# A change to a kernel

A Trainium2 kernel in Tile. Each change is traced through the code before it is run; then its result is given, and at the end why.

## The inputs

From the reference program:

~~~python
D_MODEL = 1024
BATCH = 1
SEQ = 256
DEPTH = 2
HEAD_DIM = 64
MIX_WIDTH = D_MODEL
N_MIXERS = 4
GROUP_WIDTH = MIX_WIDTH // N_MIXERS
DIL_HEADS = GROUP_WIDTH // HEAD_DIM
DIL_PATTERNS = ((128, 1), (512, 4), (2048, 16))
DIL_MAX_WIN = 2048
Q_BLOCK = 128
NSA_HEADS = GROUP_WIDTH // HEAD_DIM
NSA_CMP_LEN = 32
NSA_CMP_STRIDE = 16
NSA_CMP_HIDDEN = 256
NSA_SEL_LEN = 64
NSA_TOPN = 16
NSA_WIN = 512
NSA_BRANCHES = 3
FORCE_BONUS = 1.0e4
GLA_HEADS = 4
GLA_DV = GROUP_WIDTH // GLA_HEADS
GLA_DK = GLA_DV // 2
GLA_RANK = 16
GLA_TAU = 16.0
GLA_CHUNK = 16
S5_GROUP = 16
S5_GROUPS = GROUP_WIDTH // S5_GROUP
S5_STATE = 64
D_FF = 2752
N_EXPERTS = 8
TOP_K = 2
D_FF_EXPERT = 3584
N_SOFTMAX_HEADS = DIL_HEADS + NSA_HEADS
EPS = 1e-6
NEG_INF = -1e30
PROJ_WIDTH = sum(w for _, w in PROJ_LAYOUT)
kernel_name = "hybrid_parallel_mixer_block"
~~~

The reference program's inputs, by name, type and shape:

~~~text
x: float32 [1, 256, 1024]
norm1_g: float32 [2, 1024]
w_in: float32 [2, 1024, 2460]
dil_qk_g: float32 [2, 2, 64]
nsa_qk_g: float32 [2, 4, 64]
nsa_cmp_pos: float32 [2, 2, 32, 64]
nsa_cmp_w1: float32 [2, 2, 2048, 256]
nsa_cmp_w2: float32 [2, 2, 256, 64]
gla_wa2: float32 [2, 16, 128]
gla_ba: float32 [2, 128]
gla_norm_g: float32 [2, 64]
s5_a_re: float32 [2, 16, 64]
s5_a_im: float32 [2, 16, 64]
s5_b_re: float32 [2, 16, 64, 16]
s5_b_im: float32 [2, 16, 64, 16]
s5_c_re: float32 [2, 16, 16, 64]
s5_c_im: float32 [2, 16, 16, 64]
s5_d: float32 [2, 256]
s5_log_dt: float32 [2, 16]
s5_glu_w: float32 [2, 256, 256]
s5_glu_b: float32 [2, 256]
out_norm_g: float32 [2, 1024]
w_out: float32 [2, 1024, 1024]
norm2_g: float32 [2, 1024]
ffn_w_gate: float32 [1, 1024, 2752]
ffn_w_up: float32 [1, 1024, 2752]
ffn_w_down: float32 [1, 2752, 1024]
moe_router_w: float32 [1, 1024, 8]
moe_router_b: float32 [1, 8]
moe_w_gate: float32 [1, 8, 1024, 3584]
moe_w_up: float32 [1, 8, 1024, 3584]
moe_w_down: float32 [1, 8, 3584, 1024]
~~~

## The kernel

This version passes the check below. Parts that the changes do not touch are left out, as marked.

~~~python
import math
from contextlib import ExitStack
import numpy as np
import concourse.bass as bass
import concourse.tile as tile
from concourse import mybir
F32 = mybir.dt.float32
F32R = mybir.dt.float32r
I32 = mybir.dt.int32
AF = mybir.ActivationFunctionType
ALU = mybir.AluOpType
AX = mybir.AxisListType
E = mybir.EngineType
P = 128
D = 1024
# ... lines 16 to 20 left out
NE = 8
# ... lines 22 to 35 left out
TWO_PI = 2.0 * math.pi
PI_A = 6.28125
PI_B = 0.0019350051879882812
# ... lines 39 to 42 left out
PI_C = TWO_PI - PI_A - PI_B
# ... lines 44 to 47 left out
               ("gla_k", 128), ("gla_v", 256), ("gla_a", 16), ("gla_r", 256), ("s5_u", 256)):
    OFF[_n] = (_o, _w)
    _o += _w
PAR = {}
_o = 0
for _n, _w in (("on", 8), ("dqg", 1), ("dkg", 2), ("nqg", 1), ("kcg", 2), ("ksw", 1),
               ("pos", 32), ("w2k", 256), ("w2v", 128), ("wa2", 128), ("gng", 64), ("s5d", 2),
               ("gw", 512), ("gb", 2), ("br", 256), ("bi", 256), ("cr", 256), ("ci", 256)):
    PAR[_n] = (_o, _w)
    _o += _w
PARW = _o
CST = {}
_o = 0
for _n, _w in (("id", 128), ("o256", 128), ("b64", 128), ("sl", 32), ("hm", 4), ("h2", 2), ("du", 256)):
# ... lines 62 to 69 stand in the diff
CAW = 2304
def _constants():
    c = np.zeros((P, CSTW), np.float32)
    def put(n, v):
        o, w = CST[n]
        c[:, o:o + w] = np.asarray(v, np.float32).reshape(P, w)
    p = np.arange(P)
    put("id", np.eye(P))
    put("o256", np.full((P, P), 1.0 / 256))
    put("b64", (p[:, None] // 64 == p[None, :] // 64) / 64.0)
    put("hm", p[:, None] // 32 == np.arange(4)[None, :])
    put("sl", (p[:, None] % 32 == np.arange(32)[None, :] % 16) & (np.arange(32)[None, :] % 16 < 15)
        & (p[:, None] // 64 == np.arange(32)[None, :] // 16))
    put("h2", p[:, None] // 64 == np.arange(2)[None, :])
    put("du", np.concatenate([p[:, None] == (p % 64 + 64 * i)[None, :] for i in range(2)], 1))
    e = np.arange(8)
    cm = np.zeros((P, CMW), np.float32)
# ... lines 87 to 92 stand in the diff
    t, tp = p[:, None], p[None, :]
    for l in range(7):
        w = 1 << l
        mid = tp // (2 * w) * (2 * w) + w
        sec = tp % (2 * w) >= w
        M[:, l] = np.where(sec, (mid <= t) & (t <= tp), (tp < t) & (t < mid))
        i2 = np.arange(64)[None, :]
        i = i2 // w * 2 * w + w + i2 % w
        mk[:, l] = (t // (2 * w) == i // (2 * w)) & (t % (2 * w) < w)
    M[:, 8] = M[:, 6]
    M[:, 7] = t > tp
    M[:, 9] = t <= tp
    g[:, :1280] = M.reshape(P, -1)
    g[:, 1280:] = mk.reshape(P, -1)
    a = np.zeros((P, CAW), np.float32)
    d = 128 + p[:, None] - np.arange(256)[None, :]
    mult = (d <= 128).astype(np.float64) + (d % 4 == 0) + (d % 16 == 0)
    ok = (d >= 0) & (mult > 0)
    lnm = np.log(np.where(ok, mult, 1.0))
# ... lines 112 to 115 left out
    sl = (2.0 ** (-2.0 * np.arange(4) - 1))[None, None, :, None]
    dist = tt - (cc * 16 + 31)
    val = (dist >= 0) & (cc < 15) & (sl > 0)
    a[:, 0:1024] = bd.reshape(P, -1)
    a[:, 1024:2048] = bn.reshape(P, -1)
    a[:, 2048:2176] = np.where(val, -sl * dist, NEGB).reshape(P, -1)
    a[:, 2176:2304] = val.reshape(P, -1)
    return c, g, a, cm
def _layout(inp):
# ... lines 125 to 127 left out
    r["cst"], r["cg"], r["ca"], r["cm"] = _constants()
    L = NL
    par = np.zeros((L, P, PARW), np.float32)
    def put(n, l, v, rows=slice(None)):
# ... lines 132 to 135 left out
    for l in range(L):
# ... lines 137 to 148 left out
        put("pos", l, f["nsa_cmp_pos"][l].reshape(2, 16, P).transpose(2, 0, 1))
# ... lines 150 to 152 left out
        put("wa2", l, f["gla_wa2"][l], slice(0, 16))
        put("wa2", l, f["gla_ba"][l][None], slice(64, 65))
# ... lines 155 to 176 left out
    def cols(l, *names):
        out = []
        for n in names:
            if isinstance(n, int):
                out.append(np.zeros((D, n), np.float32))
            else:
                o, w = OFF[n]
                out.append(f["w_in"][l][:, o:o + w])
# ... lines 185 to 208 left out
    for g in range(FFG):
        a, b = 256 * g, min(256 * g + 256, D_FF)
        for i, k in enumerate(("ffn_w_gate", "ffn_w_up")):
# ... lines 212 to 220 left out
    moe = np.empty((NE, 7, 6, P, 2048), np.float32)
    for i, k in enumerate(("moe_w_gate", "moe_w_up")):
        w = f[k][0].reshape(NE, 2, 4, P, 7, 512)
        moe[:, :, 2 * i:2 * i + 2] = w.transpose(0, 4, 1, 3, 2, 5).reshape(NE, 7, 2, P, 2048)
    w = f["moe_w_down"][0].reshape(NE, 7, 2, 2, P, D)
    moe[:, :, 4:6] = w.transpose(0, 1, 2, 4, 3, 5).reshape(NE, 7, 2, P, 2048)
    r["moe"] = moe
# ... lines 228 to 230 left out
class Build:
# ... lines 232 to 239 left out
    def mm(self, out, lhsT, rhs, start, stop):
        self.nc.tensor.matmul(out, lhsT, rhs, start=start, stop=stop, skip_group_check=True)
    def weights(self, cx, name, ring, hl, keep=0):
        self.ring, self.nhl, self.iraw, self.ihl, self.keep = ring, hl, 0, 0, keep
        if ring.strip("w"):
            self.wx = cx.enter_context(self.tc.tile_pool(name=name, bufs=1, side="right", reuse_waits="tile"))
    def load(self, src, cuts=1, halves=2):
        ring = self.ring
        c = ring[self.iraw % len(ring)]
        t = (self.wp if c == "w" else self.wx).tile([P, 2048], F32, name="raw", tag="raw" + c, bufs=ring.count(c))
        for c in range(cuts):
            s = slice(2048 // cuts * c, 2048 // cuts * (c + 1))
            s = slice(s.start, min(s.stop, 1024 * halves))
            i = self.nc.sync.dma_start(t[:, s], src[:, s])
            if self.iraw < self.keep:
                self.tc.keep_in_program_order(i)
        self.iraw += 1
        return [t[:, 1024 * i:1024 * i + 1024] for i in range(halves)]
    def split(self, raw, g=None, tail=None, start=1, key=None, place=None):
        out = []
        for j, r in enumerate(raw):
            eng = g[j] if type(g) is tuple else g
            if key is not None and LO[self.l][2 * key + j] == "g":
                eng = self.nc.gpsimd
            if place and j == 0:
                hi, lo = place
                r = r.rearrange("p (a b) -> p a b", a=8)
            else:
                i = self.ihl % (HL + self.nhl)
                self.ihl += 1
                pool, n = (self.wx, self.nhl) if i < self.nhl else (self.wp, HL)
                hi = pool.tile([P, 1024], F32R, name="whi", tag="whi", bufs=n)
                lo = pool.tile([P, 1024], F32R, name="wlo", tag="wlo", bufs=n)
            self.last_hi = self.nc.scalar.activation(hi, r, AF.Copy).ins
            def sub(lo=lo, r=r, hi=hi, eng=eng or self.nc.vector):
                self.last_lo = eng.tensor_sub(lo, r, hi.bitcast(F32)).ins
            if tail is not None and j >= start:
                tail.append(sub)
            else:
                sub()
            out.append((hi, lo))
        return out
# ... lines 282 to 289 left out
    def rsqrt(self, pool, out, in_, scale, tag):
        nc = self.nc
        nc.scalar.activation(out, in_, AF.Ln, bias=self.eps, scale=scale)
        nc.scalar.activation(out, out, AF.Exp, scale=-0.5)
    def run(self):
        tc, nc, a = self.tc, self.nc, self.a
        with ExitStack() as ctx:
            self.cp = ctx.enter_context(tc.tile_pool(name="cp", bufs=1))
# ... lines 298 to 303 left out
            self.wp = ctx.enter_context(tc.tile_pool(name="wp", bufs=1, reuse_waits="tile"))
            with tc.tile_pool(name="tabp", bufs=1, reuse_waits="tile") as self.tabp:
                s5p = self.tabp.tile([P, 72], F32, name="s5p")
                nc.scalar.dma_start(s5p, a["s5p"])
                for T in range(2):
                    for h in range(2):
                        c = slice(512 * h, 512 * h + 512)
# ... lines 311 to 326 left out
            self.moe()
    def poly8(self, pool, x, coef, f, n):
        g = self.nc.vector
        bc = lambda t, m: t[:, None, :].to_broadcast([P, m, n])
# ... lines 331 to 335 left out
        ev, od = (coef[:, 4 * f * i:4 * f * i + 4 * f, None].to_broadcast([P, 4 * f, n]) for i in range(2))
# ... lines 337 to 347 left out
    def reduce_(self, pool, x, n, inv, parts):
        g = self.nc.vector
        k, r, t = (pool.tile([P, n], F32, name=f"rd{i}", tag=f"rd{i}") for i in range(3))
        g.tensor_scalar(k, x, inv, MAGIC, op0=ALU.mult, op1=ALU.add)
        g.tensor_scalar(k, k, -MAGIC, None, op0=ALU.add)
        for c in parts:
            g.tensor_scalar(t, k, -c, None, op0=ALU.mult)
# ... lines 355 to 357 left out
    def exp_acc(self, out, in_, pool, n, coef):
        g = self.nc.vector
        x = pool.tile([P, n], F32, name="eax", tag="eax")
        ti = pool.tile([P, n], I32, name="eai", tag="eai")
# ... lines 362 to 364 left out
        g.tensor_scalar(k, k, 127.0, 8388608.0, op0=ALU.add, op1=ALU.mult)
        g.tensor_copy(ti, k)
        g.tensor_mul(out, q[:, 0], ti.bitcast(F32))
    def s5_setup(self, s5p):
# ... lines 369 to 375 left out
        with tc.tile_pool(name="s5t", bufs=1, side="right") as sp:
# ... lines 377 to 387 left out
            _, r = self.reduce_(sp, th, n, 1.0 / TWO_PI, (PI_A, PI_B, PI_C))
# ... lines 389 to 449 left out
    def norm_T(self, pool, gain, hi, lo, tags, first=None):
# ... lines 451 to 455 left out
        half = [slice(512 * h, 512 * h + 512) for h in range(2)]
        with self.tc.manual_schedule(engines={E.Activation, E.DVE}):
# ... lines 458 to 463 left out
        for T in range(2):
# ... lines 465 to 478 left out
        for kp in range(4):
# ... lines 480 to 492 left out
        self.last = (i1.ins, self.last_lo if first else i2.ins)
    def after(self):
        cx = ExitStack()
# ... lines 496 to 500 left out
        for _ in range(n):
            self.mm(t, w, x, True, True)
    def layer(self, l):
        tc, nc, a = self.tc, self.nc, self.a
        with ExitStack() as lx:
            self.weights(lx, f"wl{l}", "w" * RAW, 0)
            hp = lx.enter_context(tc.tile_pool(name=f"hp{l}", bufs=2, reuse_waits="tile"))
            lp = lx.enter_context(tc.tile_pool(name=f"lp{l}", bufs=1, reuse_waits="tile"))
# ... lines 509 to 512 left out
            self.pp = lx.enter_context(tc.tile_pool(name=f"pp{l}", bufs=1, space=bass.MemoryType.PSUM, reuse_waits="tile"))
            self.mixers(l, hp, lp)
    def ps(self, tag, shape, name):
        return self.pp.tile(shape, F32, name=name, tag=tag, bufs=self.psb[tag])
    def groups_T(self, hT, groups, tail=False):
        hi, lo = hT
        late = []
# ... lines 520 to 539 left out
        for j, W in enumerate(W2):
            self.groups_T(self.hT, [(W, p[:, j], True)])
        return p
    def mixers(self, l, hp, lp):
        tc, nc, a = self.tc, self.nc, self.a
        self.l = l
        hi = hp.tile([P, 8, S], F32R, name="hhi", tag="hT")
        lo = hp.tile([P, 8, S], F32R, name="hlo", tag="hT")
# ... lines 548 to 552 left out
        with tc.tile_pool(name=f"np{l}", bufs=1, reuse_waits="tile") as npool:
            if l == 0:
                ones = npool.tile([P, P], mybir.dt.bfloat16, name="ones")
# ... lines 556 to 558 left out
        self.hT = (hi, lo)
        with ExitStack() as mx:
            ap, sp, gp = (mx.enter_context(tc.tile_pool(name=f"{n}{l}", bufs=1, reuse_waits="tile"))
# ... lines 562 to 565 left out
            for ch in ORDER[l]:
                if ch == " ":
                    continue
                if ch == "M":
                    self.mh = hp.tile([P, 8, S], F32R, name="mhi", tag="hT")
# ... lines 571 to 582 left out
    def wout(self, l, m):
        ws = [c for c in ORDER[l] if c in "0123"]
        W = self.split(self.load(self.a["wout"][l, m]), key=10 + m)
        first, last = m == int(ws[0]), m == int(ws[-1])
        for T in range(2):
            s = slice(T * P, T * P + P)
            for h in range(2):
                po = self.acc[2 * T + h]
                c = slice(512 * h, 512 * h + 512)
                for kk in range(2):
                    k = 2 * m + kk
                    wh, wl = W[kk]
# ... lines 595 to 609 left out
    def p_kc(self):
# ... lines 611 to 619 left out
        pc = self.ps("a", [P, 2, S], "w_cmp")
# ... lines 621 to 624 left out
        pos = self.par_("pos").rearrange("p (a j) -> p a j", a=2)
# ... lines 626 to 663 left out
    def p_gv(self):
        nc, r, lp, win = self.nc, self.r, self.lp, self.a["win"][self.l]
        hi, lo = self.hT
# ... lines 667 to 680 left out
        for T in range(2):
            nc.scalar.activation(gv[:, T], pv[T], AF.Copy)
        yield
    def p_gr(self):
        nc, r, gp, win = self.nc, self.r, self.gp, self.a["win"][self.l]
        hi, lo = self.hT
        p = self.ps("w", [P, 2, S], "w_gr")
        for jj, (wh, wl) in enumerate(self.split(self.load(win[9]), key=9)):
# ... lines 689 to 704 left out
        for T in range(2):
            nc.scalar.activation(sq[:, T], y[:, T], AF.Square, accum_out=ss[:, T:T + 1])
        self.rsqrt(ap, rs, ss, 1.0 / S, "xr")
        for T in range(2):
# ... lines 709 to 740 left out
        nc.scalar.activation(out, out, AF.Exp, scale=-1.0)
# ... lines 742 to 825 left out
    def m_gla(self):
# ... lines 827 to 832 left out
        M = cg[:, 0:1280].rearrange("p (l t) -> p l t", l=10)
# ... lines 834 to 839 left out
        for T in range(2):
# ... lines 841 to 852 left out
        for T in range(2):
            self.mm(dp[:, T], qk[:, T * P:T * P + P], self.cst_("hm"), True, True)
        ds = gp.tile([P, 2, 4], F32, name="gds")
        v.tensor_copy(ds, dp)
        idb = self.cst_("id")[:, None, :].to_broadcast([P, 4, P])
        for T in range(2):
            g.tensor_mul(ST[:, T], idb, ds[:, T, :, None].to_broadcast([P, 4, P]))
        yield
        for lp in range(4):
# ... lines 862 to 865 left out
            E = gp.tile([P, 2, S], F32, name="gE")
# ... lines 867 to 900 left out
        for h in range(4):
            hh = slice(64 * h, 64 * h + 64)
# ... lines 903 to 908 left out
        v.tensor_reduce(ss, sq, axis=AX.X, op=ALU.add)
# ... lines 910 to 933 left out
    def m_dil(self):
        nc, ap, ca, r = self.nc, self.ap, self.r["ca"], self.r
        v, g = nc.vector, nc.gpsimd
        idn = self.cst_("id")
# ... lines 938 to 964 left out
        pt = ap.tile([P, 4, P], F32, name="pt", bufs=2)
# ... lines 966 to 970 left out
        for tl in range(2):
# ... lines 972 to 980 left out
            pt = ap.tile([P, 2, 2, P], F32, name="pt", bufs=2)
            nc.scalar.activation(pt, t, AF.Copy)
            for pr in range(2):
                h = 2 * tl + pr
                c = slice(256 + 64 * h, 256 + 64 * h + 64)
                for k in range(2):
                    self.mm(op[:, 4 + h], pt[:, pr, k], gv[:, k, c], k == 0, k == 1)
# ... lines 988 to 991 left out
        v.tensor_mul(y.rearrange("p t (h d) -> p (t h) d", d=64), op, rc[:, :, None].to_broadcast([P, 8, 64]))
# ... lines 993 to 996 left out
    def m_nsa(self):
        nc, ap, r = self.nc, self.ap, self.r
        v, g = nc.vector, nc.gpsimd
        idn = self.cst_("id")
# ... lines 1001 to 1004 left out
        v.scalar_tensor_tensor(flat(qn), flat(nq), self.par_("nqg"), rr, op0=ALU.mult, op1=ALU.mult)
# ... lines 1006 to 1010 left out
        nc.scalar.activation(nvT, nk[:, 1], AF.Copy)
        rr = self.qknorm(nk[:, 0])
        kn = ap.tile([P, S], F32, name="nkn")
        v.scalar_tensor_tensor(kn, nk[:, 0], self.par_("ksw"), rr, op0=ALU.mult, op1=ALU.mult)
        nv = self.lp.tile([P, 2, P], F32, name="nv")
        t = self.ps("t", [P, 2, P], "nvt")
        for T in range(2):
            nc.tensor.transpose(t[:, T], nvT[:, T * P:T * P + P], idn)
        nc.scalar.activation(nv, t, AF.Copy)
# ... lines 1020 to 1023 left out
        for pr in range(2):
            v.tensor_scalar(kz[:, pr], kd, self.cst_("h2")[:, pr:pr + 1], None, op0=ALU.mult)
# ... lines 1026 to 1030 left out
        for tl in range(2):
# ... lines 1032 to 1035 left out
            for pr in range(2):
                for br in range(2):
                    i = 4 * tl + 2 * pr + br
                    self.softmax_seg(p0[:, pr, br], s0[:, pr, br], bn[:, 2 * tl + pr, P:S], nm[:, i:i + 1], den[:, i:i + 1])
                    nc.tensor.transpose(t[:, pr, br], p0[:, pr, br], idn)
            pt = ap.tile([P, 2, 2, P], F32, name="pt", bufs=2)
            nc.scalar.activation(pt, t, AF.Copy)
            for pr in range(2):
                for br in range(2):
                    self.mm(op[:, 4 * tl + 2 * pr + br], pt[:, pr, br], nv[:, 0, 64 * br:64 * br + 64], True, True)
            yield
        nc.scalar.activation(osb[:, 0], op, AF.Copy)
        op = self.ps("o", [P, 8, 64], "no1")
        for h in range(4):
# ... lines 1050 to 1054 left out
            for br in range(2):
                i = 8 + 2 * h + br
                self.softmax_seg(p1[:, br], s1[:, br], bn[:, h, :], nm[:, i:i + 1], den[:, i:i + 1])
                for k in range(2):
                    nc.tensor.transpose(t[:, br, k], p1[:, br, k * P:k * P + P], idn)
            pt = ap.tile([P, 2, 2, P], F32, name="pt", bufs=2)
            nc.scalar.activation(pt, t, AF.Copy)
            for br in range(2):
                for k in range(2):
                    self.mm(op[:, 2 * h + br], pt[:, br, k], nv[:, k, 64 * br:64 * br + 64], k == 0, k == 1)
            if h < 3:
                yield
        nc.scalar.activation(osb[:, 1], op, AF.Copy)
        yield
    def m_cmp(self):
        nc, ap, r = self.nc, self.ap, self.r
        v, g = nc.vector, nc.gpsimd
        idn = self.cst_("id")
        blk = r["blk"]
        hid = self.ps("o", [P, S], "chid")
        for j in range(2):
            raws = [self.load(self.a["cw1"][self.l, i, j]) for i in range(2)]
# ... lines 1077 to 1084 left out
        nc.scalar.activation(hr, hid, AF.Copy)
        hp = self.ps("t", [P, 2, 32], "chT")
        for k in range(2):
            self.mm(hp[:, k], hr[:, k * P:k * P + P], self.cst_("sl"), True, True)
        hT = ap.tile([P, 2, 32], F32, name="chT")
# ... lines 1090 to 1092 left out
        self.gelu(hT, hy, [P, 2, 32])
        hV = ap.tile([P, 2, 4, 32], F32, name="chV")
        g.memset(hV, 0.0)
        g.tensor_copy(hV[:, :, :, 0:16], hT[:, :, None, 16:32].to_broadcast([P, 2, 4, 16]))
# ... lines 1097 to 1099 left out
        for k in range(2):
            self.mm(kc, w2k[:, k], hT[:, k, 0:16], k == 0, k == 1)
# ... lines 1102 to 1111 left out
        for pr in range(2):
            v.scalar_tensor_tensor(kcz[:, pr], kcs, kg[:, pr:pr + 1], rr, op0=ALU.mult, op1=ALU.mult)
# ... lines 1114 to 1118 left out
        for h in range(4):
            v.tensor_scalar(vb[:, h], vc, hm[:, h:h + 1], None, op0=ALU.mult)
# ... lines 1121 to 1125 left out
        for T in range(2):
            nc.tensor.transpose(gt[:, T, 0:12], ag[32:44, T * P:T * P + P], idn[32:44, 32:44])
        ga = ap.tile([P, 2, 12], F32, name="nga")
        nc.scalar.activation(ga, gt[:, :, 0:12], AF.Exp, scale=-1.0)
        v.tensor_scalar(ga, ga, 1.0, 1e37, op0=ALU.add, op1=ALU.min)
# ... lines 1131 to 1133 left out
        for T in range(2):
# ... lines 1135 to 1138 left out
        v.scalar_tensor_tensor(cp, csv, 0.125, cb, op0=ALU.mult, op1=ALU.add)
        cm = ap.tile([P, 8], F32, name="ncm")
        v.tensor_reduce(cm, cp, axis=AX.X, op=ALU.max)
        v.tensor_sub(cp, cp, cm[:, :, None].to_broadcast([P, 8, 16]))
        nc.scalar.activation(cp, cp, AF.Exp)
        v.tensor_reduce(cm, cp, axis=AX.X, op=ALU.add)
        v.reciprocal(cm, cm)
        v.tensor_mul(cm.rearrange("p (t h) -> p t h", t=2), cm.rearrange("p (t h) -> p t h", t=2), gav[:, :, :, 0])
# ... lines 1147 to 1149 left out
        v.tensor_mul(cpp[:, :, 0:16], cp, cm[:, :, None].to_broadcast([P, 8, 16]))
        t = self.ps("t", [P, 2, P], "nct")
        for T in range(2):
            nc.tensor.transpose(t[:, T], cpp[:, 4 * T:4 * T + 4].rearrange("p a b -> p (a b)"), idn)
# ... lines 1154 to 1156 left out
        for T in range(2):
            self.mm(oc[:, T], cpt[:, T], vb.rearrange("p h d -> p (h d)"), True, True)
        y = self.sp.tile([P, 2, S], F32, name="ny", tag="s5cc")
        nc.scalar.activation(y, oc, AF.Copy)
# ... lines 1161 to 1167 left out
        g.tensor_mul(ov, ov, rc[:, :, None].to_broadcast([P, 16, 64]))
# ... lines 1169 to 1177 left out
    def ffn(self, l):
        tc, nc, a = self.tc, self.nc, self.a
        v = nc.vector
        with ExitStack() as cx:
            fp = cx.enter_context(tc.tile_pool(name="fp", bufs=2, reuse_waits="tile"))
            self.weights(cx, "fw", "w" * RAW + "x" * 3, 2)
            self.ihl = 1
            self.psb = {"w": 4, "y": 4}
            self.pp = cx.enter_context(tc.tile_pool(name="fpp", bufs=1, space=bass.MemoryType.PSUM, reuse_waits="tile"))
            hi = fp.tile([P, 8, S], F32R, name="fhi", bufs=1)
            lo = fp.tile([P, 8, S], F32R, name="flo", bufs=1)
            pre = self.split(self.load(a["ffn"][0, 0]))
            with tc.tile_pool(name="fnp", bufs=1, reuse_waits="tile") as npool:
                self.norm_T(npool, self.gn[:, 2 * l + 1], hi, lo, "yyyy")
            hT = (hi, lo)
            y = [[self.ps("y", [P, 512], f"fy{T}{h}") for h in range(2)] for T in range(2)]
            def gateup(g):
                with self.after():
                    Wg = self.split(self.load(a["ffn"][g, 0])) if g else pre
                    Wu = self.split(self.load(a["ffn"][g, 1], 1, 2 if g < FFG - 1 else 1))
                hs = []
                ps = [self.ps("w", [P, 2, S], "fgu") for _ in range(2)]
                if g == 0:
                    for i, W in enumerate((Wg, Wu)):
                        self.groups_T(hT, [(W[j], ps[j][:, i], True) for j in range(2)])
                for j in range(2):
                    p = ps[j]
                    if g:
                        for i, W in enumerate((Wg, Wu)):
                            if j < len(W):
                                self.groups_T(hT, [(W[j], p[:, i], True)])
                    n = P if j < len(Wu) else P // 2
                    s = fp.tile([P, S], F32, name="fs")[:n]
                    self.silu = nc.scalar.activation(s, p[:n, 0], AF.Silu).ins
                    v.tensor_mul(s, s, p[:, 1] if n == P else p[n:, 0])
                    hh = fp.tile([P, S], F32R, name="fhh", bufs=4)[:n]
                    hl = fp.tile([P, S], F32R, name="fhl", bufs=4)[:n]
                    nc.scalar.activation(hh, s, AF.Copy)
                    v.tensor_sub(hl, s, hh.bitcast(F32))
                    hs.append((hh, hl))
                return hs
            def down(g, hs):
                W = self.split(self.load(a["ffn"][g, 2]))
                tiles = [(j, T) for j in range(2) for T in range(2)]
                if g == FFG - 1:
                    tiles.sort(key=lambda q: q[1])
                for j, T in tiles:
                    hh, hl = hs[j]
                    wh, wl = (w[:hh.shape[0]] for w in W[j])
                    s = slice(T * P, T * P + P)
                    for h in range(2):
                        c = slice(512 * h, 512 * h + 512)
                        f, e = g == 0 and j == 0, g == FFG - 1 and j == 1
                        self.mm(y[T][h], hh[:, s], wh[:, c], f, False)
                        self.mm(y[T][h], hh[:, s], wl[:, c], False, False)
                        self.mm(y[T][h], hl[:, s], wh[:, c], False, e)
# ... lines 1234 to 1243 left out
            for T in range(2):
                for h in range(2):
                    c = slice(512 * h, 512 * h + 512)
                    v.tensor_add(self.x[:, T, c], self.x[:, T, c], y[T][h])
            self.dump(f"xf{l}", self.x)
    def route(self, mo, then):
        tc, nc, a = self.tc, self.nc, self.a
        v, g = nc.vector, nc.gpsimd
        idn = self.cst_("id")
        xh = self.kp.tile([P, 2, D], F32R, name="xh")
        xl = self.kp.tile([P, 2, D], F32R, name="xl")
        self.g2 = g2 = self.gn[:, 3]
        M = lambda shape, name: mo.tile([P] + shape, F32, name=name)
        cm, rw, rb = self.cm, self.rw, self.rb
# ... lines 1258 to 1267 stand in the diff
        g.tensor_mul(rwg, rw, g2[:, :, None].to_broadcast([P, 8, 8]))
        with tc.tile_pool(name="rt", bufs=1, reuse_waits="tile") as rp:
            xT = rp.tile([P, 8, 2, P], F32, name="rxT")
            xn = rp.tile([P, 2, D], F32, name="rxn")
            ps = [[self.ps(n, [P, 4, P], "rtr") for _ in range(2)] for n in "wc"]
            t = self.ps("t", [P, 2, 8, 8], "rlg")
            square = lambda T: nc.scalar.activation(xn[:, T], self.x[:, T], AF.Square, accum_out=ss[:, T:T + 1])
            root = lambda T: self.rsqrt(mo, rs[:, T:T + 1], ss[:, T:T + 1], 1.0 / D, "nr")
            def turned(T):
                for k in range(8):
                    nc.tensor.transpose(ps[T][k // 4][:, k % 4], self.x[:, T, k * P:k * P + P], idn)
                nc.scalar.activation(xT[:, 0:4, T], ps[T][0], AF.Copy)
                v.tensor_copy(xT[:, 4:8, T], ps[T][1])
            then(0, (g, v), None)
            square(0)
            root(0)
            turned(0)
            square(1)
            turned(1)
            root(1)
            for T in range(2):
                for k in range(8):
                    self.mm(t[:, T], xT[:, k, T], rwg[:, k, None].to_broadcast([P, 8, 8]), k == 0, k == 7)
            self.warm(xT[:, 0, 1], xT[:, 0, 1], 10)
            for T in range(2):
                v.tensor_scalar(xn[:, T], self.x[:, T], rs[:, T:T + 1], None, op0=ALU.mult)
                nc.scalar.activation(xh[:, T], xn[:, T], AF.Copy)
                g.tensor_sub(xl[:, T], xn[:, T], xh[:, T].bitcast(F32))
            for T in range(2):
                v.scalar_tensor_tensor(lg[:, T], t[:, T, 0], rs[:, T:T + 1], rb, op0=ALU.mult, op1=ALU.add)
            tail = []
            then(1, (g, v), tail)
            self.dump("lg", lg)
            lr = lg[:, :, None, :].to_broadcast([P, 2, 8, 8])
            lc = lg[:, :, :, None].to_broadcast([P, 2, 8, 8])
            G, Q = (rp.tile([P, 2, 8, 8], F32, name=n) for n in ("rG", "rQ"))
            v.tensor_tensor(G, lr, lc, op=ALU.is_gt)
            v.tensor_tensor(Q, lr, lc, op=ALU.is_ge)
            lt = cm[:, 0:64].rearrange("p (e f) -> p e f", e=8)[:, None].to_broadcast([P, 2, 8, 8])
            v.copy_predicated(G, lt.bitcast(I32), Q)
            v.tensor_reduce(rank, G, axis=AX.X, op=ALU.add)
        v.tensor_scalar(sel, rank, 1.5, None, op0=ALU.is_lt)
        m, w = M([2, 2], "rm"), M([2, 2], "rwt")
        pp_ = self.ps("t", [P, 2, 8], "rpos")
        tri = cm[:, 192:320]
        self.mm(pp_, tri, sel, True, False)
        self.mm(pp_[:, 1], ones, sel[:, 0], False, True)
        v.tensor_scalar(ii[:, 0], rank, 0.5, None, op0=ALU.is_lt)
        v.tensor_sub(ii[:, 1], sel, ii[:, 0])
# ... lines 1317 to 1350 stand in the diff
    def experts(self):
        tc, nc, a = self.tc, self.nc, self.a
        v, g = nc.vector, nc.gpsimd
        idn = self.cst_("id")
        with ExitStack() as cx:
            ip = cx.enter_context(tc.tile_pool(name="ip", bufs=1, side="right", reuse_waits="tile"))
            self.weights(cx, "mw", "wwabcdefghiwww", 1, 14)
            raws = [self.load(a["moe"][0, 0, i]) for i in range(2)]
            self.rb = ip.tile([P, 8], F32, name="rb")
            self.cm = ip.tile([P, CMW], F32, name="cm")
            self.rw = ip.tile([P, 8, 8], F32, name="rw")
            for t, src in ((self.rw, a["rw"].rearrange("p (k e) -> p k e", k=8)), (self.rb, a["rb"]), (self.cm, a["cm"])):
                tc.keep_in_program_order(nc.sync.dma_start(t, src))
            mo = cx.enter_context(tc.tile_pool(name="mo", bufs=1, reuse_waits="tile"))
            self.psb = {"w": 3, "y": 2, "t": 1, "c": 2}
            self.pp = cx.enter_context(tc.tile_pool(name="mpp", bufs=1, space=bass.MemoryType.PSUM, reuse_waits="tile"))
            pre = []
            cx.enter_context(tc.manual_schedule(engines={E.Activation, E.DVE, E.Pool}))
            def then(i, eng, tail):
                pre.insert(0, self.split(raws[i], eng, tail, 0))
# ... lines 1371 to 1418 stand in the diff
                    p = self.ps("w", [P, 512], f"mgu{w}")
                    for hf in range(2):
                        W = get(e, c, 2 * w + hf)
                        for kk in range(4):
                            k = 4 * hf + kk
# ... lines 1424 to 1456 stand in the diff
                        j = 2 * i + jj
# ... lines 1458 to 1466 stand in the diff
                def out():
                    for hf in range(2):
                        yh, yl = rows(e, hf)
                        q = y[hf].rearrange("p (a b) -> p a b", a=4)
                        nc.scalar.activation(yh, q, AF.Copy)
                        v.tensor_sub(yl, q, yh.bitcast(F32))
                late.append(out)
            def combine(e, DT, T, hf):
                yh, yl = rows(e, hf)
                p = self.ps("c", [P, 512], "mco")
                q = p.rearrange("p (a b) -> p a b", a=4)
                self.mm(q, DT[:, T], yh, True, False)
                self.mm(q, DT[:, T], yl, False, True)
                c = slice(512 * hf, 512 * hf + 512)
                late.append(lambda: v.scalar_tensor_tensor(
                    self.x[:, T, c], p, comb[:, T, e:e + 1], self.x[:, T, c], op0=ALU.mult, op1=ALU.add))
                return c
            def flush():
# ... lines 1485 to 1523 stand in the diff
            flush()
            for hf in range(2):
                for T in range(2):
                    c = combine(pe, DT[pe], T, hf)
                    flush()
                    (nc.scalar if T else nc.sync).dma_start(self.out[:, T, c], self.x[:, T, c])
        return xh, xl
    def overflow(self, xh, xl):
        tc, nc, a = self.tc, self.nc, self.a
        v = nc.vector
        idn = self.cst_("id")
        n = nc.values_load(self.ovf[0:1, 0:1], min_val=0, max_val=P)
        with tc.If(n > 0), ExitStack() as cx:
            op = cx.enter_context(tc.tile_pool(name="ovp", bufs=1))
            dp = cx.enter_context(tc.tile_pool(name="ovd", bufs=1, space=bass.MemoryType.DRAM))
            self.psb = {"w": 2, "t": 1, "y": 4}
            self.pp = cx.enter_context(tc.tile_pool(name="ovps", bufs=1, space=bass.MemoryType.PSUM))
            cd = dp.tile([NE, P, 2], F32, name="ocd")
            cwt = op.tile([P, 8, 2], F32, name="ocwt")
            v.tensor_copy(cwt, self.cw2.rearrange("p t e -> p e t"))
            nc.sync.dma_start(cd.rearrange("e p t -> p e t"), cwt)
            xn = op.tile([P, 2, D], F32, name="oxn")
            v.tensor_add(xn, xh.bitcast(F32), xl.bitcast(F32))
            hT = op.tile([P, 8, S], F32, name="ohT")
            for k in range(8):
                t = self.ps("t", [P, 2, P], "otr")
                for T in range(2):
                    nc.tensor.transpose(t[:, T], xn[:, T, k * P:k * P + P], idn)
                v.tensor_scalar(hT[:, k], t.rearrange("p a b -> p (a b)"), self.g2[:, k:k + 1], None, op0=ALU.mult)
            with tc.For_i(0, NE, 1) as e:
                cw = op.tile([P, 2], F32, name="ocw")
                nc.sync.dma_start(cw, cd[bass.ds(e, 1)].rearrange("o p t -> p (o t)"))
                y = [[self.ps("y", [P, 512], f"oy{T}{h}") for h in range(2)] for T in range(2)]
                for c in range(7):
                    ws = []
                    for i in range(6):
                        w = op.tile([P, 2048], F32, name=f"ow{i}")
                        nc.sync.dma_start(w, a["moe"][bass.ds(e, 1), c, i].rearrange("o p f -> p (o f)"))
                        ws.append(w)
                    for j in range(4):
                        p = self.ps("w", [P, 2, S], "ogu")
                        for i in range(2):
                            for k in range(8):
                                o = 512 * (k % 4) + P * j
                                self.mm(p[:, i], ws[2 * i + k // 4][:, o:o + P], hT[:, k], k == 0, k == 7)
                        h = op.tile([P, S], F32, name="oh", bufs=2)
                        nc.scalar.activation(h, p[:, 0], AF.Silu)
                        v.tensor_mul(h, h, p[:, 1])
                        for T in range(2):
                            for hf in range(2):
                                o = 1024 * (j % 2) + 512 * hf
                                self.mm(y[T][hf], h[:, T * P:T * P + P], ws[4 + j // 2][:, o:o + 512],
                                        c == 0 and j == 0, c == 6 and j == 3)
                for T in range(2):
                    for hf in range(2):
                        c = slice(512 * hf, 512 * hf + 512)
                        v.scalar_tensor_tensor(self.x[:, T, c], y[T][hf], cw[:, T:T + 1], self.x[:, T, c],
                                               op0=ALU.mult, op1=ALU.add)
            nc.sync.dma_start(self.out, self.x)
_INS = ["x", "gn", "cst", "cg", "ca", "cm", "par", "s5p", "win", "wout", "cw1", "ffn", "moe", "rw", "rb"]
# ... lines 1584 to 1597 left out
~~~

## The check

Each version is built for the chip and then run in the instruction-level simulator with its race detector on. The run must end, and the outputs must be finite and agree with the reference within bounds. A version can fail by a data race, a semaphore race, a deadlock, NaN or inf, wrong values, a read of memory that it has not written, or a refusal by the build. The simulator fills memory that was never written with NaN and refuses most reads of bytes that still belong to an earlier tile. Tile gives a tile its slot at its first write; tiles of one tag take their slots in the order in which the code first writes them, while other ready work may be reordered; a deadlock over slots is found when the kernel is built. The race detector takes semaphore waits and drains, with what follows from them, as order. Queue order serves between TensorE's matmuls and transposes, except in the row-tile case below; on another engine it does not order a compute instruction's write after an earlier compute instruction's read, whatever the distance. It also counts as data races, when nothing orders them, two engines on one PSUM bank and 32-partition quadrant, reads included; two matmuls from different row tiles of one tiling mode into one bank and quadrant; and two Pool instructions in which different Q7 cores both read or both write the same 16 partitions, the cores being counted from each operand's start partition. A wait on an engine's compute instruction covers its earlier compute instructions. Most reads of SBUF or PSUM bytes last written under another tensor's name are refused, padding included.

## Change 1, to the kernel above

~~~diff
--- before.py
+++ after.py
@@ -62,8 +62,9 @@
     CST[_n] = (_o, _w)
     _o += _w
 CSTW = _o
-CM = {"lt": (0, 64), "iota": (64, 128), "tri": (192, 128)}
-CMW = 320
+CM = {"lt": (0, 64), "iota": (64, 128), "tri": (192, 128), "half": (320, 128), "key": (448, 8), "no": (456, 8)}
+CMW = 464
+NHEAVY = 4
 CG = {"M": (0, 1280), "mk": (1280, 448)}
 CGW = 1728
 CA = {"bd": (0, 1024), "bn": (1024, 1024), "cb": (2048, 128), "cv": (2176, 128)}
@@ -87,6 +88,9 @@
     cm[:, 0:64] = (e[None, :] < e[:, None]).reshape(1, 64)
     cm[:, 64:192] = p[None, :] + 1
     cm[:, 192:320] = p[:, None] <= p[None, :]
+    cm[:, 320:448] = p[None, :] % 64 + 1
+    cm[:, 448:456] = 7 - e + 8192 * (e == 0)
+    cm[:, 456:464] = e
     g = np.zeros((P, CGW), np.float32)
     M = np.zeros((P, 10, P), np.float32)
     mk = np.zeros((P, 7, 64), np.float32)
@@ -1258,10 +1262,13 @@
         ones = M([P], "ones")
         g.memset(ones, 1.0)
         Dm = mo.tile([P, 2, 2, P], F32R, name="Dm")
-        comb = M([2, 8], "comb")
+        table = M([5, 8], "rtab")
+        pos, comb = table[:, 0:2], table[:, 2:4]
+        slot = M([5, 8], "rslot")
+        self.order = mo.tile([P, 8], I32, name="rorder")
         self.cw2 = self.kp.tile([P, 2, 8], F32, name="cw2")
         self.ovf = self.kp.tile([P, 1], I32, name="ovf")
-        pos, lg, rank, sel = (M([2, 8], n) for n in ("pos", "rlgs", "rrank", "rsel"))
+        lg, rank, sel = (M([2, 8], n) for n in ("rlgs", "rrank", "rsel"))
         ii, tm = (M([2, 2, 8], n) for n in ("ri", "rtm"))
         ss, rs = M([2], "rss"), M([2], "rrs")
         rwg = M([8, 8], "rwg")
@@ -1317,34 +1324,56 @@
         v.tensor_mul(tm, ii, lg[:, None].to_broadcast([P, 2, 2, 8]))
         v.tensor_reduce(m, tm, axis=AX.X, op=ALU.add)
         v.tensor_mul(pos, pp_, sel)
-        def onehot(e):
+        def onehot(group):
+            c = CM["half" if group[0] >= NHEAVY else "iota"][0]
             for T in range(2):
-                for i in range(2):
-                    v.tensor_scalar(Dm[:, T, i], cm[:, 64:192], pos[:, T, e + i:e + i + 1], None, op0=ALU.is_equal)
+                for i, n in enumerate(group):
+                    q = slot[:, T, n:n + 1] if n else pos[:, T, 0:1]
+                    v.tensor_scalar(Dm[:, T, i], cm[:, c:c + P], q, None, op0=ALU.is_equal)
+        cn, key, erank, cap = (M([8], n) for n in ("rcn", "rkey", "rer", "rcap"))
+        pm = M([8, 8], "rpm")
+        no = cm[:, 456:464]
+        mx = M([1], "rmx")
         def count():
-            cn = self.ps("t", [P, 8], "rcn")
+            q = self.ps("t", [P, 8], "rcn")
             for T in range(2):
-                self.mm(cn, ones, sel[:, T], T == 0, T == 1)
-            v.tensor_reduce(mx, cn, axis=AX.X, op=ALU.max)
-        mx = M([1], "rmx")
+                self.mm(q, ones, sel[:, T], T == 0, T == 1)
+            v.tensor_copy(cn, q)
+        def arrange():
+            pt = self.mp.tile([P, 5, 8, 8], F32, name="rpt", tag="mhl", bufs=1)
+            v.tensor_mul(pt, table[:, :, None, :].to_broadcast([P, 5, 8, 8]), pm[:, None].to_broadcast([P, 5, 8, 8]))
+            v.tensor_reduce(slot, pt, axis=AX.X, op=ALU.add)
         rest = [
+            count,
+            lambda: v.scalar_tensor_tensor(key, cn, 8.0, cm[:, 448:456], op0=ALU.mult, op1=ALU.add),
+            lambda: v.tensor_tensor(pm, key[:, None, :].to_broadcast([P, 8, 8]),
+                                    key[:, :, None].to_broadcast([P, 8, 8]), op=ALU.is_gt),
+            lambda: v.tensor_reduce(erank, pm, axis=AX.X, op=ALU.add),
+            lambda: v.tensor_tensor(pm, erank[:, None, :].to_broadcast([P, 8, 8]),
+                                    no[:, :, None].to_broadcast([P, 8, 8]), op=ALU.is_equal),
             lambda: v.tensor_scalar(w[:, 0], w[:, 1], 1.0, None, op0=ALU.add),
             lambda: v.reciprocal(w[:, 0], w[:, 0]),
             lambda: v.tensor_mul(w[:, 1], w[:, 1], w[:, 0]),
             lambda: v.tensor_mul(ii, ii, w[:, :, :, None].to_broadcast([P, 2, 2, 8])),
             lambda: v.tensor_add(comb, ii[:, 0], ii[:, 1]),
-            count,
-            lambda: v.tensor_scalar(mx, mx, -float(P), 0.0, op0=ALU.add, op1=ALU.max),
+            lambda: v.tensor_copy(table[:, 4], no),
+            arrange,
+            lambda: v.tensor_copy(self.order, slot[:, 4]),
+            lambda: v.tensor_scalar(cap, erank, NHEAVY - 0.5, 64.0, op0=ALU.is_lt, op1=ALU.mult),
+            lambda: v.tensor_scalar(cap, cap, 64.0, None, op0=ALU.add),
+            lambda: v.tensor_tensor(tm[:, 0], pos, cap[:, None, :].to_broadcast([P, 2, 8]), op=ALU.is_gt),
+            lambda: v.tensor_mul(self.cw2, tm[:, 0], comb),
+            lambda: v.tensor_sub(cap, cn, cap),
+            lambda: v.tensor_reduce(mx, cap, axis=AX.X, op=ALU.max),
+            lambda: v.tensor_scalar(mx, mx, 0.0, None, op0=ALU.max),
             lambda: v.tensor_copy(self.ovf, mx),
-            lambda: v.tensor_scalar(tm[:, 0], pos, P + 0.5, None, op0=ALU.is_gt),
-            lambda: v.tensor_mul(self.cw2, tm[:, 0], comb),
         ]
-        onehot(0)
+        onehot((0,))
         v.tensor_sub(w[:, 1], m[:, 1], m[:, 0])
         nc.scalar.activation(w[:, 1], w[:, 1], AF.Exp)
         for f in tail:
             f()
-        return xh, xl, Dm, comb, onehot, rest
+        return xh, xl, Dm, slot[:, 2:4], onehot, rest
     def moe(self):
         with self.tc.tile_pool(name="kp", bufs=1, reuse_waits="tile") as self.kp:
             self.overflow(*self.experts())
@@ -1371,48 +1400,67 @@
                 if i == 0:
                     raws.append(self.load(a["moe"][0, 0, 2]))
             xh, xl, Dm, comb, onehot, rest = self.route(mo, then)
-            mp = cx.enter_context(tc.tile_pool(name="mp", bufs=2, reuse_waits="tile"))
+            mp = self.mp = cx.enter_context(tc.tile_pool(name="mp", bufs=2, reuse_waits="tile"))
             Xh, Xl = (mp.tile([P, 8, 3, P], F32R, name=n, bufs=1) for n in ("Xh", "Xl"))
             def place(e):
                 return (1 + e // 2 % 2) if e % 2 else 0
             late = []
+            reg = {0: 0}
+            def source(e, c, i):
+                if e == 0:
+                    return a["moe"][0, c, i]
+                if e not in reg:
+                    reg[e] = nc.values_load(self.order[0:1, e:e + 1], engines=(E.SP,), min_val=0, max_val=NE - 1,
+                                            skip_runtime_bounds_check_because="it is a rank of eight")
+                return a["moe"][bass.ds(reg[e], 1), c, i].rearrange("o p f -> p (o f)")
             def get(*i):
                 if pre:
                     return pre.pop()
                 if i == (0, 0, 2):
                     W = third + self.split(raws[2][1:])
                 else:
-                    W = self.split(self.load(a["moe"][i], 2 if i == (NE - 1, 6, 5) else 1))
+                    W = self.split(self.load(source(*i), 2 if i == (NE - 1, 6, 5) else 1))
                 flush()
-                if rest and i > (0, 2):
+                if rest and i > (0, 1):
                     rest.pop(0)()
                 return W
-            def gather(e, kp, tag):
-                sl = slice(0, place(e + 1) + 1, place(e + 1))
-                p = self.ps(tag, [P, 2, 2, P], "mgat")
-                for j in range(2):
-                    c = slice((2 * kp + j) * P, (2 * kp + j) * P + P)
+            def gather(group, part, tag):
+                n = len(group)
+                m = 4 // n
+                sl = slice(0, place(group[1]) + 1, place(group[1])) if n > 1 else slice(place(group[0]), place(group[0]) + 1)
+                p = self.ps(tag, [P, m, n, P], "mgat")
+                for j in range(m):
+                    c = slice((m * part + j) * P, (m * part + j) * P + P)
                     for T in range(2):
-                        r = Dm[:, T]
+                        r = Dm[:, T, 0:n]
                         self.mm(p[:, j], xh[:, T, c], r, T == 0, False)
                         self.mm(p[:, j], xl[:, T, c], r, False, T == 1)
+                few = group[0] >= NHEAVY
+                hi, lo = (slice(0, 64), slice(64, P)) if few else (slice(0, P),) * 2
                 def out():
-                    for j in range(2):
-                        k = 2 * kp + j
-                        nc.scalar.activation(Xh[:, k, sl], p[:, j], AF.Copy, scale=self.g2[:, k:k + 1])
-                    for j in range(2):
-                        k = 2 * kp + j
-                        v.scalar_tensor_tensor(Xl[:, k, sl], p[:, j], self.g2[:, k:k + 1], Xh[:, k, sl].bitcast(F32),
-                                               op0=ALU.mult, op1=ALU.subtract)
+                    for j in range(m):
+                        k = m * part + j
+                        nc.scalar.activation(Xh[:, k, sl, hi], p[:, j, :, hi], AF.Copy, scale=self.g2[:, k:k + 1])
+                    for j in range(m):
+                        k = m * part + j
+                        v.scalar_tensor_tensor((Xh if few else Xl)[:, k, sl, lo], p[:, j, :, lo], self.g2[:, k:k + 1],
+                                               Xh[:, k, sl, hi].bitcast(F32), op0=ALU.mult, op1=ALU.subtract)
                 return out
-            def slots(e):
+            def slots(i):
                 t = self.ps("t", [P, 2, P], "mdt")
                 for T in range(2):
-                    nc.tensor.transpose(t[:, T], Dm[:, T, e % 2].bitcast(F32), idn)
+                    nc.tensor.transpose(t[:, T], Dm[:, T, i].bitcast(F32), idn)
                 DT = mp.tile([P, 2, P], F32R, name="DT")
                 late.append(lambda: nc.scalar.activation(DT, t, AF.Copy))
                 return DT
+            def products(out, x, w, first, last):
+                wh, wl = w
+                self.mm(out, x[0], wh, first, False)
+                self.mm(out, x[0], wl, False, last and len(x) == 1)
+                if len(x) > 1:
+                    self.mm(out, x[1], wh, False, last)
             def gateup(e, c, mids):
+                few = e >= NHEAVY
                 j = place(e)
                 ps = []
                 for w in range(2):
@@ -1424,33 +1472,63 @@
                             wh, wl = W[kk // 2]
                             n, o = (4, p.rearrange("p (a b) -> p a b", a=4)) if len(wh.shape) == 3 else (512, p)
                             s = slice(n * (kk % 2), n * (kk % 2) + n)
-                            self.mm(o, Xh[:, k, j], wh[:, s], k == 0, False)
-                            self.mm(o, Xh[:, k, j], wl[:, s], False, False)
-                            self.mm(o, Xl[:, k, j], wh[:, s], False, k == 7)
+                            x = [q[:, k, j] for q in ((Xh,) if few else (Xh, Xl))]
+                            products(o, x, (wh[:, s], wl[:, s]), k == 0, k == 7)
                     ps.append(p)
                     for fn in mids[w]:
                         fn()
-                h = mp.tile([P, 512], F32, name="mh", bufs=1)
+                if few:
+                    gs, us = (mp.tile([P, 512], F32, name=n, tag=t, bufs=1) for n, t in (("mgs", "mh"), ("mus", "mhl")))
+                    def out():
+                        nc.scalar.activation(gs, ps[0], AF.Copy)
+                        nc.scalar.activation(us, ps[1], AF.Copy)
+                    late.append(out)
+                    return gs, us
+                h = mp.tile([P, 512], F32, name="mh", tag="mh", bufs=1)
                 def out():
                     nc.scalar.activation(h, ps[0], AF.Silu)
                     v.tensor_mul(h, h, ps[1])
                 late.append(out)
-                return h
-            def turn(h, hT, last=False):
+                return (h,)
+            def turned(h):
                 t = self.ps("t", [P, 4, P], "mht")
                 for j in range(4):
                     nc.tensor.transpose(t[:, j], h[:, j * P:j * P + P], idn)
+                return t
+            def turn(hs, hT, last=False):
+                t = turned(hs[0])
                 if last:
                     hh, hl = (q[:, 0:4, 0] for q in (Xh, Xl))
                 else:
-                    hh, hl = (mp.tile([P, 4, P], F32R, name=n, bufs=1) for n in ("mhh", "mhl"))
+                    hh, hl = (mp.tile([P, 4, P], F32R, name=n, tag=n, bufs=1) for n in ("mhh", "mhl"))
                 hT += [hh, hl]
                 def out():
                     nc.scalar.activation(hh, t, AF.Copy)
                     v.tensor_sub(hl, t, hh.bitcast(F32))
                 late.append(out)
+            def turn_gate(hs, hT):
+                t = turned(hs[0])
+                s = mp.tile([P, 4, 64], F32, name="mfs", tag="mh", bufs=1)
+                hT.append(s)
+                def out():
+                    nc.scalar.activation(s, t[:, :, 64:P], AF.Copy)
+                    v.tensor_add(s, t[:, :, 0:64], s)
+                    nc.scalar.activation(s, s, AF.Silu)
+                late.append(out)
+            def turn_up(hs, hT, last=False):
+                t = turned(hs[1])
+                s = hT.pop()
+                u = mp.tile([P, 4, 64], F32, name="mfu", tag="mhl", bufs=1)
+                hx = Xh[:, 0:4, 0] if last else mp.tile([P, 4, P], F32R, name="mhx", tag="mhh", bufs=1)
+                hT.append(hx)
+                def out():
+                    nc.scalar.activation(u, t[:, :, 64:P], AF.Copy)
+                    v.tensor_add(u, t[:, :, 0:64], u)
+                    v.tensor_mul(s, s, u)
+                    nc.scalar.activation(hx[:, :, 0:64], s, AF.Copy)
+                    v.tensor_sub(hx[:, :, 64:P], s, hx[:, :, 0:64].bitcast(F32))
+                late.append(out)
             def down(e, c, y, hT):
-                hh, hl = hT
                 for i in range(2):
                     W = get(e, c, 4 + i)
                     for jj in range(2):
@@ -1458,9 +1536,8 @@
                         wh, wl = W[jj]
                         for hf in range(2):
                             s = slice(512 * hf, 512 * hf + 512)
-                            self.mm(y[hf], hh[:, j], wh[:, s], c == 0 and j == 0, False)
-                            self.mm(y[hf], hh[:, j], wl[:, s], False, False)
-                            self.mm(y[hf], hl[:, j], wh[:, s], False, c == 6 and j == 3)
+                            products(y[hf], [q[:, j] for q in hT], (wh[:, s], wl[:, s]),
+                                     c == 0 and j == 0, c == 6 and j == 3)
             def rows(e, hf):
                 return [t[:, 4 * hf:4 * hf + 4, place(e)] for t in (Xh, Xl)]
             def collect(e, y):
@@ -1485,39 +1562,51 @@
                 while late:
                     late.pop(0)()
             third = self.split(raws[2][:1], g, place=[t[:, :, 2] for t in (Xh, Xl)])
-            for kp in range(4):
-                gather(0, kp, "ccyy"[kp])()
+            for part in range(2):
+                gather((0,), part, "c")()
             todo, prev = [], None
             DT = [None] * NE
+            groups = {0: ((1,), 4, 5, 2), 1: ((2, 3), 1, 2, 4), 3: ((4, 5), 1, 2, 4), 5: ((6, 7), 1, 2, 4)}
             for e in range(NE):
                 y = [self.ps("y", [P, 512], f"my{i}") for i in range(2)]
                 for c in range(7):
                     mids = [[], []]
+                    hT = []
                     if prev:
-                        pe, pc, py, ph = prev
-                        hT = []
-                        mids[0].append(lambda: turn(ph, hT))
+                        ph = prev[3]
+                        if len(ph) == 1:
+                            mids[0].append(lambda: turn(ph, hT))
+                        else:
+                            turn_gate(ph, hT)
+                            mids[0].append(lambda: turn_up(ph, hT))
                     if todo:
                         for T in range(2):
                             mids[T].append(lambda T=T, q=todo[0]: [combine(q, DT[q], T, hf) for hf in range(2)])
                         todo = []
-                    if e % 2 and e + 1 < NE and 2 <= c < 6:
-                        mids[0].append(lambda: late.append(gather(e + 1, c - 2, "c")))
+                    if e in groups:
+                        group, hot, first, n = groups[e]
+                        if first <= c < first + n:
+                            mids[0].append(lambda: late.append(gather(group, c - first, "c")))
                     h = gateup(e, c, mids)
                     if prev:
+                        pe, pc, py, _ = prev
                         down(pe, pc, py, hT)
                         if pc == 6:
                             collect(pe, py)
                             todo = [pe]
                     prev = (e, c, y, h)
-                    if e % 2 == 0 and c in (2, 4):
-                        DT[e + c // 4] = slots(e + c // 4)
-                    if e % 2 and e + 1 < NE and c == 1:
-                        late.append(lambda: onehot(e + 1))
+                    if e < 2 and c == 0:
+                        DT[e] = slots(0)
+                    if e and e % 2 == 0 and c in (2, 4):
+                        DT[e + c // 4] = slots(c // 4)
+                    if e in groups and c == hot:
+                        late.append(lambda: onehot(group))
             pe, pc, py, ph = prev
             flush()
             hT = []
-            turn(ph, hT, True)
+            turn_gate(ph, hT)
+            flush()
+            turn_up(ph, hT, True)
             flush()
             down(pe, pc, py, hT)
             collect(pe, py)
~~~

### Trace

1. Hunks, in order.
   - Constants: `CM` gains `half`, `key` and `no`; `CMW` goes 320 to 464; `NHEAVY = 4`.
   - `_constants`: fills columns 320:464 of `cm`.
   - `route` tiles: `table` holds `pos` and `comb`; new `slot` and `self.order` (I32).
   - `route` tail: `onehot(group)`; `rest` grows to 21 entries; `arrange` takes `pt` from `self.mp` under tag `mhl`; `count` uses PSUM tag `t`.
   - `experts`: `source` with a register on SP; `gather(group, part, tag)`; `slots(i)`; `products`.
   - `gateup`: for e >= 4 it makes `gs` (tag `mh`) and `us` (tag `mhl`). `turn_gate` takes `s` (`mh`); `turn_up` takes `u` (`mhl`) and `hx` (`mhh`).
   - `down`: loops over `hT` with `products`.
   - Main loop: `groups` table, new places for `DT`, new tail.

2. Constants. 320+128 = 448, then 456, then 464, equal to `CMW`. `half` is p%64+1, so columns q and q+64 match the same position. `key` is 7-e plus 8192 for e = 0; with `8.0*cn` at most 2048 the keys are distinct and expert 0 always has rank 0. That fits `if e == 0: return a["moe"][0, c, i]`.

3. Ranking. `pm[a,b] = key[b] > key[a]`, and its sum over b is the rank of a. Then `pm[a,b] = erank[b] == no[a]`, so `slot[t,a]` is the sum over b of table[t,b] where expert b has rank a. `slot[4]` is the expert number. `table[:, 4]`, `pos` and `comb` are all written before `arrange`. The values are right.

4. Is `rest` early enough? Pops need `i > (0, 1)`, so (0,1,0) is the first, and `down(0, 0, ...)` pops none. The chunk c=1 pops entries 0-3. The iteration c=2 pops 4-7 in `gateup` and 8-9 in `down(0,1)`. At c=3, (0,3,0) pops 10, (0,3,1) pops 11 (`arrange`) and (0,3,2) pops 12 (`self.order`). The last, 20, comes at the first `down` get of c=4. `onehot((1,))` is queued at c=4 and `values_load` first runs for (1,0,0). Both follow their writers.

5. Does `arrange` collide on `mhl`? At (0,3,1) the last `hl` belonged to `down(0,1)`, whose matmuls were emitted in iteration c=2. The next `hl` is created by `turn` in `mids[0]`, after (0,3,1). `pt` is written and reduced in between, so the slot is free. `count` takes `t` after `flush()` has run the `DT` copy of `slots(0)`, so that slot is free also.

6. Gather indices. `place` gives 0,1,0,2,0,1,0,2. Group (2,3) gives slice(0,3,2), (4,5) gives slice(0,2,1), and (6,7) gives slice(0,3,2). A gather starts at c=2 of the odd expert, after `combine` of the earlier holder of place 0 at c=1. Place 2 first holds `third`, used at (0,0,2), and is rewritten in e=1. Each `p` is 512 fp32, one bank: m*n = 4. The `j` groups run one after the other, and the Trainium skill's PSUM page says `first_mm` clears bits rather than data, so the finished columns stay.

7. Light experts' arithmetic. The stationary columns 0:64 hold hi and 64:128 hold lo. `turn_gate` and `turn_up` add the halves after the transpose, before the Silu and the product. `hx` is again hi beside lo. In `combine`, `DT` has both rows q and q+64 for a token, so the two halves of y add. Overflow cap 64 agrees with `cap`. Each DVE sum has one PSUM input.

8. Late order in the light steady state, e=4, c=1. `turn_gate` reads `gs`, which was written at the first `flush` of the preceding `down`. `s` (`mh`) follows those transposes. `turn_up` transposes `us`; `u` (`mhl`) is written at the first get of w=1, after those transposes, and is last read by `v.tensor_mul(s, s, u)`. The next `us` is written in the following `down`'s first flush, when `u` is done. `hx` lives in `mhh`, not `mhl`. The steady state closes.

9. The change of kind, e=4, c=0. Here `prev = (3, 6, y, (h,))`, so `len(ph) == 1` and the old `turn` is queued. It makes `hh` (`mhh`) and `hl` (`mhl`, `bufs=1`), both written by the flush in w=1. `gateup(4,0)` is light and ends with `late.append(out)`, where `out` does `nc.scalar.activation(us, ps[1], AF.Copy)` into tag `mhl`. Is `hl` finished with when this runs?

10. Following `down(3, 6, y, hT)` with `hT = [hh, hl]`: its first `get(3, 6, 4)` does the split and then `flush()`, which runs `out`. `gs` takes `mh`, whose `h` was already transposed. `us` needs the only `mhl` slot, still owned by `hl`. All reads of `hl` by `products`, `self.mm(out, x[1], wh, False, last)`, come after this flush: j=0,1 after the first get, and j=2,3 after `get(3, 6, 5)`.

11. Could the Activation engine go on to the second split first? The split's high half is `nc.scalar.activation(hi, r, AF.Copy)`, emitted after `us`. The block is under `tc.manual_schedule(engines={E.Activation, E.DVE, E.Pool})`, entered on `cx` for the whole of `experts`, which by its name and by the `late`/`flush` design holds those engines to code order. The Trainium skill's PSUM page also has the ScalarE queue strict FIFO. So the circle is: `us` waits for the release of `hl`; that needs the matmuls with j=2,3; those need `wh` of (3,6,5); that copy stands behind `us` on the Activation engine. Nothing breaks it: `hl` is not read from another buffer and the tag has one slot. A race is not the result, since Tile makes `us` wait for the slot.

12. Remaining places. The heavy path never writes `mhl` in that flush, as only `h` (`mh`) is written there. In the tail, `turn_gate`, flush, `turn_up(..., True)` uses place 0 of `Xh`, free after `combine(6)` at e=7, c=1. The lambda's `group` keeps its value until the next get flushes, within the same e. `DT` has two slots: DT[2] is queued at e=2, c=2, after `combine(0)` at e=1, c=1, and DT[3] at c=4, after `combine(1)` at e=2, c=1. `self.order` is an int32 read on SP with the bounds check skipped, within 0..7. The space added is about 1.5 KiB; the total cannot be formed from the printed lines.

13. Weighing. Values, gathers and register loads close. One fault stands: at e=4, c=0 the copy into `us` asks for the single `mhl` slot while `hl` of expert 3's last chunk still has readers that depend on a later Activation instruction. It holds on every schedule that keeps the Activation order, and a slot cycle is found when the kernel is built, ahead of any simulated value. The only doubt is the exact strictness of `manual_schedule`, whose body is not printed. The forecast is a deadlock.

Verdict before the run: it deadlocks (chance of passing: 8 in 100).

### Result

The version deadlocked.

~~~text
DeadlockException: Deadlock detected!
Tile mus_10046 (needed by I-10058, InstActivation from kernel.py::1484) is waiting for a slot of tag 'mhl' of pool 'mp' (bufs=1); all of that tag's slots are held by mhl_10005.
Tile raw_10416 (needed by I-10417, InstDMACopy from kernel.py::257) is waiting for a slot of tag 'rawb' of pool 'mw' (bufs=1); all of that tag's slots are held by raw_10071.
If the tiles on a line above must be live at the same time, raise bufs= for their tag or give some of them another tag.
  line 1683, in kernel: with tile.TileContext(nc) as tc:
~~~

## Trying a fix

Steps 9 to 11 found this: mus_10046 is `us`, mhl_10005 is `hl`, the only `mhl` slot. raw_10416 waiting on raw_10071 is likely the stalled weight stream. At that change of kind `hl` can lie in `Xl` place 0, which light experts leave unused.

~~~diff
--- before.py
+++ after.py
@@ -1498,8 +1498,6 @@
             def turn(hs, hT, last=False):
                 t = turned(hs[0])
-                if last:
-                    hh, hl = (q[:, 0:4, 0] for q in (Xh, Xl))
-                else:
-                    hh, hl = (mp.tile([P, 4, P], F32R, name=n, tag=n, bufs=1) for n in ("mhh", "mhl"))
+                hh = mp.tile([P, 4, P], F32R, name="mhh", tag="mhh", bufs=1)
+                hl = Xl[:, 0:4, 0] if last else mp.tile([P, 4, P], F32R, name="mhl", tag="mhl", bufs=1)
                 hT += [hh, hl]
                 def out():
@@ -1576,5 +1574,5 @@
                         ph = prev[3]
                         if len(ph) == 1:
-                            mids[0].append(lambda: turn(ph, hT))
+                            mids[0].append(lambda: turn(ph, hT, e == NHEAVY))
                         else:
                             turn_gate(ph, hT)
~~~

At e=4, c=0 `us` now follows the `hl` of chunk (3,5), whose matmuls are already emitted. Place 0 of `Xl` was last read by `combine(2)` at e=3, c=1 and is next written by `collect(4)`, so no data there is lost. No space is added. The light path beyond this point was never scheduled, so a hidden slot cycle, a race or wrong values remain the main risk. Chance of passing: 77 in 100.

The patched version passed the check.

The pass confirms the cycle of steps 9 to 11 and that nothing hidden behind it fails the check; no chip ran the patched version. The patch cures the fault, adds no order and gives up nothing of the change. "which light experts leave unused" is false: `collect(4)` writes `Xl` place 0, but only after these reads. Two slots for `mhl` would also give `us` a free slot, for 2 KiB per partition; that was not tested, and whether the space is there cannot be told from the printed lines. That the raw tile's wait follows from the cycle is a guess.

## Why change 1 failed

The deciding rule is the build's: a tile whose tag has no free slot waits for the last use of a tile that holds one, so a wait whose release depends on work behind it in the same engine's order never ends. Code order on the Activation engine comes from `manual_schedule`, whose body is not printed. In the kernel before the change `mhl` held only `hl`, renewed by the next `turn` after `down` had been emitted.

On a chip. The build stops while the instructions are being ordered, so no program exists and nothing reaches a chip.

The trace in hindsight. The forecast was right. Steps 9 to 11 decided it, and they hold.

Step 12 is false in "The space added is about 1.5 KiB": `cm` adds 576 bytes, `pm` 256, four [8] tiles 128, `slot` 160, `order` 32, and `table` 32 net of the old `pos` and `comb`, 1184 bytes before padding.

Step 6 is incomplete in "A gather starts at c=2 of the odd expert": group (1,) starts at e=0, c=5.

Step 11 leaned on the unprinted body of `manual_schedule`, and step 13 said so; both results fit that reading. The pop counts of step 4 recount correctly. No second fault was named, and the patched version showed none.

To carry over. When a new tile joins a one-slot tag and is written from a deferred queue, find where that queue is flushed at each change between old and new paths. Check that the slot's last reader does not need work queued behind the new write on the same engine.
